# A change to a kernel

A Trainium2 kernel in raw Bass for eight cores. Each change is traced through the code before it is run; then its result is given, and at the end why.

## The inputs

From the reference program:

~~~python
D_MODEL = 1024
BATCH = 8
SEQ = 2048
DEPTH = 4
N_MIXERS = 3
N_A_LAYERS = (DEPTH + 2) // 3
N_B_LAYERS = (DEPTH + 1) // 3
N_C_LAYERS = DEPTH // 3
A_CHUNK = 128
A_GROUPS = 8
A_WIDTH = 3 * D_MODEL
A_GROUP_DIM = A_WIDTH // A_GROUPS
B_WIDTH = D_MODEL
B_WINDOWS = (2, 4, 8, 16)
B_GROUPS = len(B_WINDOWS)
B_GROUP_DIM = B_WIDTH // B_GROUPS
C_WIDTH = D_MODEL
C_KERNEL = 31
MLP_HIDDEN = 4 * D_MODEL
EPS = 1e-6
kernel_name = "interleaved_gmlp_pool_conformer_trunk"
def setup_inputs(seed: int = 0) -> dict:
    key = jax.random.key(seed)
    ks = iter(jax.random.split(key, 32))
    def nrm(shape, scale):
        return jax.random.normal(next(ks), shape, jnp.float32) * scale
    def gain(shape, noise=0.05):
        return 1.0 + nrm(shape, noise)
    na, nb, nc = N_A_LAYERS, N_B_LAYERS, N_C_LAYERS
    return {
        "x": nrm((BATCH, SEQ, D_MODEL), 1.0),
        "norm_mix": gain((DEPTH, D_MODEL)),
        "norm_mlp": gain((DEPTH, D_MODEL)),
        "norm_final": gain((D_MODEL,)),
        "a_w_in": nrm((na, D_MODEL, 2 * A_WIDTH), D_MODEL ** -0.5),
        "a_b_in": nrm((na, 2 * A_WIDTH), 0.01),
        "a_vn_g": gain((na, A_WIDTH)),
        "a_vn_b": nrm((na, A_WIDTH), 0.01),
        "a_w_s": nrm((na, A_GROUPS, A_CHUNK, A_CHUNK), A_CHUNK ** -0.5),
        "a_b_s": gain((na, A_GROUPS, A_CHUNK), 0.1),
        "a_w_out": nrm((na, A_WIDTH, D_MODEL), A_WIDTH ** -0.5),
        "b_w_in": nrm((nb, D_MODEL, B_WIDTH), D_MODEL ** -0.5),
        "b_w_grp": nrm((nb, B_GROUPS, B_GROUP_DIM, B_GROUP_DIM), B_GROUP_DIM ** -0.5),
        "b_b_grp": nrm((nb, B_GROUPS, B_GROUP_DIM), 0.01),
        "b_scale": gain((nb, B_WIDTH), 0.1),
        "b_w_out": nrm((nb, B_WIDTH, D_MODEL), B_WIDTH ** -0.5),
        "c_w_in": nrm((nc, D_MODEL, 2 * C_WIDTH), D_MODEL ** -0.5),
        "c_w_dw": nrm((nc, C_KERNEL, C_WIDTH), C_KERNEL ** -0.5),
        "c_b_dw": nrm((nc, C_WIDTH), 0.01),
        "c_ln_g": gain((nc, C_WIDTH)),
        "c_ln_b": nrm((nc, C_WIDTH), 0.01),
        "c_w_out": nrm((nc, C_WIDTH, D_MODEL), C_WIDTH ** -0.5),
        "m_w1": nrm((DEPTH, D_MODEL, MLP_HIDDEN), D_MODEL ** -0.5),
        "m_w2": nrm((DEPTH, MLP_HIDDEN, D_MODEL), MLP_HIDDEN ** -0.5),
    }
~~~

## The kernel

This version passes the check below. Parts that the changes do not touch are left out, as marked.

~~~python
import numpy as np
from contextlib import ExitStack
import concourse.bass as bass
import concourse.mybir as mybir
from concourse.bass_utils import run_bass_kernel_spmd
F32 = mybir.dt.float32
F32R = mybir.dt.float32r
BF16 = mybir.dt.bfloat16
AF = mybir.ActivationFunctionType
ALU = mybir.AluOpType
DSIZE = {F32: 4, F32R: 4, BF16: 2}
D = 1024
KC = 8
AW = 3072
ACJ = 24
# ... lines 16 to 24 left out
    def add(name, ncols):
        nonlocal n
        cols[name] = n
        n += ncols
# ... lines 29 to 32 left out
    for ia in range(2):
# ... lines 34 to 55 left out
    for ia in range(2):
# ... lines 57 to 66 left out
class Res:
    live = []
    def __init__(self, lo=None, hi=None):
        self.lo, self.hi = lo, hi
        self.w = set()
        self.r = set()
        self.subs = []
        self.dead = False
        if lo is not None:
            keep = []
            for o in Res.live:
                if o.lo < hi and lo < o.hi:
                    self.r |= o.used()
                    o.kill()
                    if o.lo < lo:
                        keep.append(Res._rest(o, o.lo, lo))
                    if o.hi > hi:
                        keep.append(Res._rest(o, hi, o.hi))
                else:
                    keep.append(o)
            keep.append(self)
            Res.live = keep
    def used(self):
        u = self.w | self.r
        for x in self.subs:
            u |= x.used()
        return u
    def kill(self):
        self.dead = True
        for x in self.subs:
            x.kill()
    @staticmethod
    def _rest(o, lo, hi):
        n = Res()
        n.lo, n.hi, n.r, n.dead = lo, hi, o.used(), True
        return n
    def split(self, n):
        l = []
        for _ in range(n):
            x = Res()
            x.w, x.r = set(self.w), self.used()
            l.append(x)
        self.subs += l
        return l
# ... lines 111 to 115 left out
class Bank(Res):
    def __init__(self):
        super().__init__()
        self.refs = []
        self.phys = None
    def v(self, f=lambda t: t[:]):
        return Lazy(self, f)
def _r(a):
    return a.get() if isinstance(a, Lazy) else a
def I(_method, *args, **kwargs):
    return lambda e: getattr(e, _method)(*[_r(a) for a in args], **{k: _r(v) for k, v in kwargs.items()})
# ... lines 127 to 133 left out
class Sched:
# ... lines 135 to 143 left out
    def dma_key(self, name):
        self.dma_keys.append(name)
        return name
    def op(self, eng, fns, rd=(), wr=(), cost=0.1, dma=None, nbytes=0, table=None, after=(), tag="", port=False, lat=None):
        if not isinstance(fns, (list, tuple)):
            fns = [fns]
        o = Op()
        o.i, o.eng, o.fns, o.cost, o.dma, o.nbytes, o.table, o.tag = len(self.ops), eng, fns, cost, dma, nbytes, table, tag
        o.lat = self.DMA_LAT if lat is None else lat
        o.port = port or (eng == "pool" and dma is None)
        deps = set(after)
        banks = []
        for r in rd:
            assert not r.dead, tag
            deps |= r.w
        for r in wr:
            assert not r.dead, tag
            deps |= r.used()
        for r in rd:
            r.r.add(o.i)
        for r in wr:
            r.w = {o.i}
            r.r = set()
            r.subs = []
        for r in list(rd) + list(wr):
            if isinstance(r, Bank) and r not in banks:
                banks.append(r)
                r.refs.append(o.i)
        deps.discard(o.i)
        o.deps, o.banks = deps, banks
        self.ops.append(o)
        return o.i
# ... lines 176 to 283 left out
    def emit(self, block, banks):
# ... lines 285 to 335 left out
        def play(eng):
            def body(e):
# ... lines 338 to 341 left out
                for lst, o in plan[eng]:
# ... lines 343 to 349 left out
                    o.fns[-1](e).then_inc(sems[o.pos], 1 if o.dma is None else 16)
# ... lines 351 to 363 left out
def c_pe(n, cols=512):
    return n * (cols * 0.4167 + 1.5) * 1e-3 if cols >= 256 else n * 0.06
def c_act(n=512):
    return 0.19 + n / 1250.0
def c_dve(n=512, mode=1):
    return 0.155 + n / (960.0 * mode)
def c_pool(n=512):
    return 0.2 + n / 470.0
NSLOT = 5
SLOT_ELEMS = 4096
NSQ = 3
KB = 1024
HT_OFF = 0
SM_OFF = 70 * KB
def build_program(S, layers, final):
    assert S % 512 == 0
    NT = S // 512
    nc = bass.Bass("TRN2", target_bir_lowering=False)
    es = ExitStack()
    Res.live = []
    sc = Sched(nc, es)
    kinds = sorted(set(l % 3 for l in layers))
    dram = {}
    def din(name, shape):
        dram[name] = nc.dram_tensor(name, list(shape), F32, kind="ExternalInput").ap()
    din("x", (NT, 128, KC, 512))
    din("pvec", (128, NPCOL))
    if 0 in kinds:
        din("a_w_in", (2, 12, 128, 4096))
# ... lines 393 to 399 stand in the diff
        din("b_w_out", (1, 2, 128, 4096))
    if 2 in kinds:
        assert S == 2048
        din("c_w_in", (1, 4, 128, 4096))
        din("c_taps", (1, 4, 128, 32 * 48))
        din("c_b_dw", (D,))
        din("c_w_out", (1, 2, 128, 4096))
        x_spill = nc.dram_tensor("x_spill", [NT, 128, 5, 512], F32, kind="Internal").ap()
    if layers:
        din("m_w1", (4, 16, 128, 2048))
        din("m_w2", (4, 16, 128, 2048))
    out_d = nc.dram_tensor("out", [NT, 128, KC, 512], F32, kind="ExternalOutput").ap()
    top = nc.sbuf_usable_end
    cur = [(nc.sbuf_base + 31) // 32 * 32]
    used = {}
    def place(name, shape, dt, off, nres):
        used[name] = used.get(name, 0) + 1
# ... lines 417 to 420 left out
    def pers(name, shape, dt, nres=1):
        t, rs, size = place(name, shape, dt, cur[0], nres)
# ... lines 423 to 425 left out
    xT, x_r = pers("xT", (128, KC, S), F32, KC * NT)
    x_part = {}
    def xr(kc, tt, cs=slice(0, 512)):
        return x_part[(kc, tt, cs.start)] if cs.stop - cs.start < 512 else x_r[kc * NT + tt]
    xs = lambda kc, tt: xT[:, kc, tt * 512:(tt + 1) * 512]
    ring = []
# ... lines 432 to 443 left out
    for i in range(NSQ):
        t, (r,) = pers(f"sq{i}", (128, 512), F32)
        sqb.append((t, nc.alloc_sbuf_tensor_at(f"sqr{i}", [128, 512], F32R, offset=r.lo), r))
    sacc, (sacc_r,) = pers("sacc", (128, 512), F32)
    acc1, (acc1_r,) = pers("acc", (128, 512), F32R)
    rsb = [pers(f"rs{i}", (128, 512), F32) for i in range(2)]
    Z0 = cur[0]
    def zone(name, shape, dt, off, nres=1):
        return place(name, shape, dt, Z0 + off, nres)[:2]
    def xzone(name, shape, dt, off, nres=1):
        assert off + int(np.prod(shape[1:])) * DSIZE[dt] <= 5 * 4 * S
        return place(name, shape, dt, X_OFF + 3 * 4 * S + off, nres)[:2]
    if layers:
        m_pre = nc.dram_tensor("m_pre", [2, 16, 128, 2048], BF16, kind="Internal").ap()
        pre_r = [[Res() for _ in range(16)] for _ in range(2)]
# ... lines 459 to 472 stand in the diff
        n = a * b // parts
        rs = r.split(parts) if parts > 1 else [r]
# ... lines 475 to 481 stand in the diff
        return sc.op("sp", I("dma_start", out=out, in_=in_), rd=rd, wr=wr, cost=0.06, dma=sc.dma_key(name),
                     nbytes=nbytes, after=after, tag=name)
    sp_dma("params", pv[:], dram["pvec"], wr=[pv_res], nbytes=128 * NPCOL * 4)
    first_x = []
    def load_x(tt, qs=range(4), after=()):
        for q in qs:
            o = sp_dma(f"x{tt}_{q}", xT[:, 2 * q:2 * q + 2, tt * 512:(tt + 1) * 512], dram["x"][tt, :, 2 * q:2 * q + 2, :],
                       wr=[xr(2 * q, tt), xr(2 * q + 1, tt)], nbytes=128 * 4096, after=after)
            first_x.append(o)
    load_x(0)
    if not layers or layers[0] % 3:
        for tt in range(1, NT):
# ... lines 494 to 507 left out
    def sum_squares(tt, acc, acc_r, eng="pool", after=(), cs=slice(0, 512), order=range(KC), run=None):
# ... lines 509 to 526 left out
    def warm(n, after=()):
        bk = Bank()
        sc.op("pe", [MM(bk.v(lambda t: t[:, 0:128]), sel[:], sel[:], True, True) for _ in range(n)], rd=[sel_res], wr=[bk], cost=c_pe(n, 128),
              after=after, tag="warm")
    def rms(tt, dst=None, mode="pool", cs=slice(0, 512), after=()):
# ... lines 532 to 535 left out
        bk = Bank()
        n = cs.stop - cs.start
        if mode == "pe" and n == 128:
            for kc in range(0, KC, 2):
                _, sq, sq_r = next_sq()
# ... lines 541 to 549 left out
        if mode == "pe":
            for kc in range(KC):
                _, sq, sq_r = next_sq()
# ... lines 553 to 569 left out
    def rmsnorm_steps(tt, gcol, hT, hr, mode="pool", rs=None, after=(), order=range(KC)):
        rs, rs_r = rs or rms(tt, None, mode, after=after)
        yield
        for k, kc in enumerate(order):
            sc.op("dve", I("scalar_tensor_tensor", out=hT[:, kc, :], in0=xs(kc, tt),
                           scalar=pv[:, gcol + kc:gcol + kc + 1], in1=rs, op0=ALU.mult, op1=ALU.mult),
                  rd=[xr(kc, tt), rs_r, pv_res], wr=[hr[kc]], cost=c_dve(), port=True, tag="hT")
            if k % 2:
                yield
    def run_all(steps):
        for _ in steps or ():
            pass
    def rmsnorm(*args, **kwargs):
        run_all(rmsnorm_steps(*args, **kwargs))
    def add_to_x(dc, tt, bk, cs=slice(0, 512)):
        sc.op("dve", I("tensor_tensor", out=xs(dc, tt)[:, cs], in0=bk.v(lambda t, cs=cs: t[:, cs]), in1=xs(dc, tt)[:, cs], op=ALU.add),
              rd=[bk], wr=[xr(dc, tt, cs)], cost=c_dve(cs.stop - cs.start), tag="xadd")
    def add_both(dc, tt, bk):
        out = xT[:, dc, tt * 512:(tt + 2) * 512].rearrange("p (a c) -> p a c", a=2)
        sc.op("dve", I("tensor_tensor", out=out, in0=bk.v(lambda t: t[:].unsqueeze(1).broadcast_to([128, 2, 512])), in1=out, op=ALU.add),
              rd=[bk], wr=[xr(dc, tt), xr(dc, tt + 1)], cost=c_dve(1024), tag="xadd")
    def add_pool(dc, tt, bk, tmp):
        t, r = tmp
        sc.op("act", I("activation", out=t, in_=bk.v(), func=AF.Copy), rd=[bk], wr=[r], cost=c_act(), tag="xcopy")
        sc.op("pool", I("tensor_tensor", out=xs(dc, tt), in0=xs(dc, tt), in1=t, op=ALU.add), rd=[r], wr=[xr(dc, tt)], cost=c_pool(),
              port=True, tag="xaddp")
# ... lines 596 to 607 stand in the diff
        h, hn, rst, A = {}, {}, {}, {}
        first = [True]
        pn = [22]
        rsx_ = []
        H = {}
# ... lines 613 to 619 stand in the diff
            t, (r,) = zone("m_t", (128, 512), BF16, off)
            return t, r
        def prep(tt, mode):
            if raw_first and tt < 2:
                h[tt] = mix_h4(tt)
                hT, hr = h[tt]
                for kc in range(KC):
                    scale_x(kc, tt, gcol, hT[:, kc, :], [hr[kc]], "act")
                rst[tt] = rms(tt, None, mode)
                yield
                hn[tt] = mix_h4(tt + 2)
            else:
                if tt == 2:
                    rsx_.append(zone("m_rsx", (128, 512), F32, POOL_OFF + POOL_N * KB))
                rs = rms(tt, (rsx_[0][0][:], rsx_[0][1][0]) if tt >= 2 else None, mode, after=hold if tt == 1 else ())
# ... lines 635 to 649 stand in the diff
                                 cost=0.75, dma=key, nbytes=512 * 2048, tag="load", lat=LOAD_LAT)
            w_ops.append(last_load[0])
            return (t,) + views(t, r)
        def load_pre(kind, idx):
            t, r, key = take_slot()
            v, vr = views(t, r)
            sc.op("pool", I("dma_start", out=t[:, 512:2048], in_=dram["m_w%d" % (kind + 1)][l, idx, :, 512:2048], max_dma_last_dim=8192),
                  wr=[vr[k] for k in QUADS[1:4]], cost=0.75, dma=key, nbytes=512 * 1536, tag="load", lat=LOAD_LAT)
# ... lines 658 to 669 stand in the diff
                      wr=[pre_r[kind][idx]], cost=0.06, dma=st_key[slot_of(t)], nbytes=256 * 2048, tag="keep", lat=LOAD_LAT)
        def square(bk, p, b, i, k):
            a, ar = A[(p, b, i, k)] = tile()
            sc.op("act", I("activation", out=a[:], in_=bk.v(), func=AF.Square), rd=[bk], wr=[ar], cost=c_act(), tag="sqr")
        def relu(bk):
            sc.op("act", I("activation", out=bk.v(), in_=bk.v(), func=AF.Relu), wr=[bk], cost=c_act(), tag="relu")
        def G1(p, b, i):
            if p:
                G1s(p, b, i)
                return
            t_, v, vr = load_raw("m_w1", b * 4 + i)
            if b:
                h.update(hn)
                hn.clear()
                rst.clear()
            w = four(v)
# ... lines 686 to 718 left out
        def G1s(p, b, i):
            w, wr_ = load_pre(0, b * 4 + i)
            a, f, e, g = Bank(), Bank(), Bank(), Bank()
            def prod(bk, hk, wk, start):
                mm = MM if start else MORE
                sc.op("pe", [mm(bk.v(), w[wk][:, k, :], H[hk][0][:, k, :], start and k == 0, k == 3) for k in range(4)],
                      rd=[wr_[wk]] + H[hk][1], wr=[bk], cost=c_pe(4), tag="W1")
# ... lines 726 to 757 left out
        def G2(p, b, d):
# ... lines 759 to 761 left out
            if p:
                w, wr_ = load_pre(1, b * 4 + d)
            else:
                t_, v, wr_ = load_raw("m_w2", b * 4 + d)
# ... lines 766 to 770 left out
            def prod(bk, ak, wk, start, outs):
                mm = MM if start else MORE
                ts = [A[(p, b, i, ak)] for i in range(H_BLK)]
                sc.op("pe", [mm(bk.v(), w[wk][:, i, :], ts[i][0][:], start and i == 0, i == H_BLK - 1) for i in range(H_BLK)],
                      rd=[wr_[wk]] + [r for _, r in ts], wr=[bk], cost=c_pe(4), tag="W2")
                if len(outs) == 2:
                    add_both(*x12, bk)
                elif relief and ak in relief:
                    xn[0] += 1
                    add_pool(*outs[0], bk, xtemp[xn[0] % len(xtemp)])
                else:
                    add_to_x(*outs[0], bk)
# ... lines 783 to 789 left out
        def plain_block(p, b):
            ws = [load_raw("m_w2", b * 4 + d)[1:] for d in range(4)]
            ws = [(four(v), r) for v, r in ws]
            for t in range(2):
                tt = 2 * p + t
                parts = ((0, 512),)
                if t:
                    parts = ((0, 256), (256, 384), (384, 512))
                    for dc in range(KC):
                        rs = xr(dc, tt).split(3)
                        x_part.update(((dc, tt, c[0]), r) for c, r in zip(parts, rs))
                for p0, p1 in parts:
                    cs = slice(p0, p1)
                    for dc in range(KC):
                        bk = Bank()
                        w, wr_ = ws[dc % 4]
                        for n in range(2):
                            wk = f"W{n + 1}{dc // 4 + 1}"
# ... lines 808 to 827 left out
        early = [prep(tt, "dve" if raw_first and tt == 0 else "pool") for tt in range(2)]
# ... lines 829 to 835 left out
        for tt in hn:
            hT, hr = hn[tt]
            rs, rs_r = rst[tt]
            for kc in range(KC):
# ... lines 840 to 845 left out
                else:
                    sc.op("dve", I("scalar_tensor_tensor", out=hT[:, kc, :], in0=xs(kc, tt), scalar=pv[:, gcol + kc:gcol + kc + 1],
                                   in1=rs, op0=ALU.mult, op1=ALU.mult), rd=[xr(kc, tt), rs_r, pv_res], wr=[hr[kc]], cost=c_dve(),
                          port=True, tag="hT")
# ... lines 850 to 881 left out
        while work:
            step()
        if not last and nxt:
            for tt in (2, 3):
                run_all(nxt.after_steps(tt))
                run_all(nxt.late_steps(tt))
    def mix_h4(tt):
        return zone(f"mh{tt}", (128, KC, 512), BF16, 8 * KB * tt, KC)
    hall = nc.alloc_sbuf_tensor_at("hall", [128, KC, S], BF16, offset=Z0)
    def mix_hall(tt):
        return hall[:, :, tt * 512:(tt + 1) * 512], [Res(Z0 + kc * 2 * S + tt * 1024, Z0 + kc * 2 * S + tt * 1024 + 1024) for kc in range(KC)]
    class MixA:
# ... lines 894 to 904 stand in the diff
                yield
        def after_steps(self, tt):
            if tt == 0:
                self.h[tt] = mix_h(tt)
                yield from rmsnorm_steps(tt, self.gcol, *self.h[tt], rs=self.rs0)
        def late_steps(self, tt):
            return ()
        def setup(self, off, after=()):
            ia = self.ia
# ... lines 914 to 916 left out
            wsr = nc.alloc_sbuf_tensor_at(f"a_wsr{ia}", [128, 8, 128], F32R, offset=ws_r.lo)
            bs, (bs_r,) = zone("a_bs", (128, 8, 128), F32, off + 4 * KB)
            sp_dma(f"a_ws{ia}", ws[:], dram["a_w_sT"][ia], wr=[ws_r], nbytes=128 * 4096, after=after)
            sp_dma(f"a_bs{ia}", bs[:], dram["a_b_s"][ia].partition_broadcast(128), wr=[bs_r], nbytes=128 * 4096, after=after)
# ... lines 921 to 933 left out
        def body(self, first, early, hold):
            ia, h = self.ia, self.h
            v, v_r = zone("a_v", (128, 4, AW), BF16, 22 * KB, 24)
# ... lines 937 to 939 left out
            UOFF = 46 * KB
# ... lines 941 to 944 left out
            def vr(tt, c, vp):
# ... lines 946 to 953 left out
            late_u = [None]
            if first:
# ... lines 956 to 958 left out
                sc.op("pool", I("dma_start", out=brow[0:1, :], in_=dram["a_bv"][ia:ia + 1, :], max_dma_last_dim=8192), wr=[br_r], cost=0.75,
                      dma=sc.dma_key("a_brow"), nbytes=4 * AW, tag="bv")
# ... lines 961 to 990 left out
            def load_v(vp, parts=1, after=()):
                return load_w("a_w_in", ia, 6 + vp, (8, 512), after=after, parts=parts) + (parts,)
            def V(tt, vp, slot):
                hT, hr = raw.get(tt) or h[tt]
                wv, wvr, parts = slot
                bks = [Bank() for c in range(4)]
                for q in range(parts):
                    ks = range(q * KC // parts, (q + 1) * KC // parts)
                    for c in range(4):
                        sc.op("pe", [MM(bks[c].v(), hT[:, kc, c * 128:(c + 1) * 128], wv[:, kc, :], kc == 0, kc == KC - 1)
                                     for kc in ks], rd=[wvr[q] if parts > 1 else wvr] + [hr[kc] for kc in ks], wr=[bks[c]],
                              cost=c_pe(len(ks)), tag="V")
                for c in range(4):
                    bk = bks[c]
                    bs = bvb[:, vp * 512:(vp + 1) * 512]
                    if tt in raw:
                        sc.op("dve", I("scalar_tensor_tensor", out=bk.v(), in0=bk.v(), scalar=r4[:, tt, c, 0:1], in1=bs,
                                       op0=ALU.mult, op1=ALU.add), rd=[bv_r[vp], r4_r[tt]], wr=[bk], cost=c_dve(), tag="vbias")
                    else:
                        sc.op("dve", I("tensor_tensor", out=bk.v(), in0=bk.v(), in1=bs, op=ALU.add),
                              rd=[bv_r[vp]], wr=[bk], cost=c_dve(), tag="vbias")
                    sc.op("act", I("activation", out=vs(tt, c, vp, 0, 512), in_=bk.v(), func=AF.Gelu_apprx_tanh),
                          rd=[bk], wr=[vr(tt, c, vp)], cost=c_act(), table="gelu", tag="gelu")
                    sc.op("dve", I("bn_stats", out=st[:, tt % 2, c, vp, :], in_=vs(tt, c, vp, 0, 512)),
                          rd=[vr(tt, c, vp)], wr=[st_r[tt % 2 * 24 + c * 6 + vp]], cost=c_dve(), tag="bn")
# ... lines 1016 to 1038 left out
            def SP(tt, cj):
# ... lines 1040 to 1047 left out
                sc.op("dve", I("scalar_tensor_tensor", out=v4, in0=v4, scalar=pv[:, self.vgcol + cj:self.vgcol + cj + 1],
                               in1=Sm[:, cj:cj + 1, :].broadcast_to([128, 4, 128]), op0=ALU.mult, op1=ALU.add),
                      rd=[S_r[cj], pv_res], wr=[bk], cost=c_dve(560), tag="gate")
                sc.op("dve", I("tensor_tensor", out=uT[:, cj, :], in0=bk.v(), in1=uT[:, cj, :], op=ALU.mult),
                      rd=[bk], wr=[u_r[cj]], cost=c_dve(), tag="ug")
            def free_x(q):
                for kc in (2 * q, 2 * q + 1):
                    for t2 in range(2, NT):
                        x_r[kc * NT + t2] = Res(X_OFF + (kc * NT + t2) * 2048, X_OFF + (kc * NT + t2 + 1) * 2048)
            def USP(tt):
                lag = 3
                wu = wur = None
                for cj in range(ACJ + lag):
                    if cj < ACJ:
                        if cj % 4 == 0:
                            wu, wur = load_w("a_w_in", ia, cj // 4, (8, 512))
                            if first and max(pair, default=0) < tt + 1 < NT and tt not in pair and cj // 4 < 4:
                                load_x(tt + 1, (cj // 4,), [last_load[0]])
# ... lines 1066 to 1078 stand in the diff
                            wt, wr_ = sl[q // 2]
                            o = sc.op("pe", [MM(bk.v(), wt[:, cj % 12, dci * 128:(dci + 1) * 128], uT[:, cj, :], cj == 0, cj == ACJ - 1)
                                             for cj in range(q * 6, q * 6 + 6)], rd=[wr_] + u_r[q * 6:q * 6 + 6],
                                      wr=[bk], cost=c_pe(6), tag="WO")
                        add_to_x(dcp * 2 + dci, tt, bk)
                        if mid and dcp * 2 + dci == 2:
                            mid([o])
            if first:
                w0 = load_v(0, 4, [[]] + [first_x[q:q + 1] for q in range(3)])
                V(0, 0, w0)
            if pair:
                w1 = load_v(1, 2, [first_x[3:4]] * 2)
                load_x(1, after=w_ops[-2:-1])
                start_tile(1)
                V(0, 1, w1)
                V(1, 0, w0)
                V(1, 1, w1)
                for vp in range(2, 6):
                    w = load_v(vp, 1, first_x[-2:-1])
                    third.append(last_load[0])
                    V(0, vp, w)
                    if vp == 5:
                        ST(0)
                        norm_raw(0)
                    V(1, vp, w)
            elif first:
                for vp in range(1, 6):
                    V(0, vp, load_v(vp))
                    third.append(last_load[0])
                ST(0)
                norm_raw(0)
# ... lines 1110 to 1116 stand in the diff
                    uT, u_r = zone("a_uT", (128, ACJ, 512), BF16, UOFF, ACJ)
                if pair and tt == 0:
# ... lines 1119 to 1135 stand in the diff
            self.gcol = PCOLS[f"norm_mix{l}"]
            self.h = [None] * NT
            self.rs = {}
        def norm(self, tt):
            self.h[tt] = mix_h(tt)
            rmsnorm(tt, self.gcol, *self.h[tt], rs=self.rs.get(tt))
        def pre_steps(self, tt):
            self.rs[tt] = rms(tt)
            yield
        def after_steps(self, tt):
            if tt < 2:
                self.h[tt] = mix_h(tt)
                yield from rmsnorm_steps(tt, self.gcol, *self.h[tt], rs=self.rs[tt])
# ... lines 1149 to 1154 left out
        def setup(self, off):
# ... lines 1156 to 1160 left out
            wgs, wgs_r, _ = take_slot()
# ... lines 1162 to 1175 left out
            for hh in range(2):
                w_, wr_ = wo[hh]
# ... lines 1178 to 1185 left out
            for hh in range(2):
                w_, wr_ = wo[hh]
                for j in range(4):
                    dc = hh * 4 + j
# ... lines 1190 to 1193 left out
        def body(self, first, early, hold):
            W = self.W
# ... lines 1196 to 1211 left out
            def S1(tt):
                hT, hr = h[tt]
                for hh in range(2):
                    w_, wr_ = load_w("b_w_in", 0, hh, (8, 512))
# ... lines 1216 to 1261 left out
            def S2(tt):
                for dc in range(KC):
                    bk = Bank()
                    hh = dc // 4
# ... lines 1266 to 1294 left out
    class MixC:
# ... lines 1296 to 1303 left out
        def pre_steps(self, tt):
            run, (run_r,) = rsb[tt]
            self.pre[tt] = (run, run_r)
            for k, kc in enumerate(KORDER[:-1]):
                sq, sq_r = (run, run_r) if k == 0 else next_sq()[::2]
                sc.op("act", I("activation", out=sq[:], in_=xs(kc, tt), func=AF.Square), rd=[xr(kc, tt)], wr=[sq_r], cost=c_act(), tag="sq")
                if k:
                    sc.op("pool", I("tensor_tensor", out=run[:], in0=run[:], in1=sq[:], op=ALU.add), rd=[sq_r], wr=[run_r], cost=c_pool(),
                          port=True, tag="sqadd")
                if k % 2:
                    yield
        def after_steps(self, tt):
# ... lines 1316 to 1321 left out
            sp_dma(f"spill{tt}", x_spill[tt], xT[:, 3:8, tt * 512:(tt + 1) * 512], rd=[xr(kc, tt) for kc in range(3, 8)],
                   nbytes=128 * 5 * 2048)
# ... lines 1324 to 1339 left out
        def body(self, first, early, hold):
# ... lines 1341 to 1364 left out
            ub = []
# ... lines 1366 to 1401 left out
            early = []
# ... lines 1403 to 1438 left out
            def conv(i, k, b, T_, yt, yt_r):
# ... lines 1440 to 1448 left out
                last_pe[0] = sc.op("pe", fns, rd=[tr, yr], wr=[bk], cost=c_pe(12, 128), tag="conv")
                Q, first_c, _ = stages[i]
                c1 = k * 64 + b * 32
                c0 = c1 - first_c
                u, u_r = ub[i]
                cut = ((0, 4), (4, 16)) if i == len(stages) - 1 else ((0, 16),)
                for p0, p1 in cut:
                    sc.op("dve", I("tensor_tensor", out=u[:, p0:p1, c0:c0 + 32],
                                   in0=bk.v(lambda t_, p0=p0, p1=p1: t_[:].rearrange("p (c q) -> p q c", q=16)[:, p0:p1, :]),
                                   in1=bdw[0][0][:, Q * 256 + c1:Q * 256 + c1 + 32].unsqueeze(1).broadcast_to([128, p1 - p0, 32]),
                                   op=ALU.add), rd=[bk] + bdw[0][1], wr=[u_r[c0 // 32 * len(cut) + (p0 > 0)]], cost=c_dve(32 * (p1 - p0)), tag="cu")
            def ur(i, q):
                u_r = ub[i][1]
                return u_r[q >= 4::2] if i == len(stages) - 1 else u_r
            def bn(i, q):
# ... lines 1464 to 1469 stand in the diff
            cms = {}
            built = {}
            def build(i, j):
                Q = stages[i][0]
                built[(i, j)] = taps(*units[i][j], *cms[Q], "dve" if j % 4 == 3 or i > 2 and j % 2 else "pool")
            for i, (Q, c0, nc_) in enumerate(stages):
                if c0 == 0:
                    w, wr_ = load_w("c_w_in", 0, Q, (8, 512))
                    cm, cm_r = load_w("c_taps", 0, Q, (1, 1536))
                    cms[Q] = (cm[:, 0, :], cm_r)
                if i == 1:
                    yt, yt_r = xregion()
                if i:
                    pQ, pc, pn = stages[i - 1]
                    transp(range(pc // 64, (pc + pn) // 64), y[min(pQ, 1)][0], y[min(pQ, 1)][1][pc // 64:(pc + pn) // 64], yt, yt_r)
                    if pn == 256:
                        u, (u_r,) = zone(f"c_u{pQ}", (128, 16, 256), F32, U_OFF[pQ] * KB, 1)
                        ub.append((u, u_r.split(8)))
# ... lines 1488 to 1497 stand in the diff
                    pu = units[i - 1]
                    for j in range(len(pu)):
                        at.setdefault(2 + j // 2 * 3, []).append(j)
# ... lines 1501 to 1506 stand in the diff
                        conv(i - 1, *pu[j], built[(i - 1, j)], yt, yt_r)
                    if 0 < i < 4 and s >= 16 - n_bn:
                        m = 16 // n_bn
                        for q in range(m * (s - 16 + n_bn), m * (s - 15 + n_bn)):
                            bn(i - 1, q)
            for j in range(2):
                build(4, j)
            transp((3,), y[1][0], y[1][1][3:4], yt, yt_r, halves=True)
            sc.op("act", I("activation", out=rr[:, 0:1], in_=rr[:, 0:1], func=AF.Silu), rd=[yt_r[3][0]], wr=[rr_r], cost=0.2, table="silu", tag="touch")
            wo = [load_w("c_w_out", 0, hh, (8, 512)) for hh in range(2)]
# ... lines 1517 to 1519 left out
            u, (u_r,) = zone("c_u3b", (128, 16, 64), F32, U_OFF[3] * KB, 1)
            ub.append((u, u_r.split(4)))
# ... lines 1522 to 1533 left out
            for i in range(2):
                t, r, _ = take_slot()
# ... lines 1536 to 1547 left out
            def normed(qg, Q):
                z, z_r = zb[qg % 2]
                zt_, zt_r = zt[qg % 2]
                for q4 in range(4):
                    q = qg * 4 + q4
                    for i in (Q,) if Q < 3 else (3, 4):
                        _, c0, n = stages[i]
                        o = z[:, q4, Q * 256 + c0:Q * 256 + c0 + n]
                        u, u_r = ub[i][0], ur(i, q)
# ... lines 1557 to 1573 left out
            def cwo(qg, dc, bk, k0, k1):
                w, wr_ = wo[dc // 4]
# ... lines 1576 to 1584 left out
            for Q in range(4):
                normed(0, Q)
                for kc in (2 * Q, 2 * Q + 1):
                    for dc in range(5):
                        cwo(0, dc, bks[dc], kc, kc + 1)
            stats(1)
            for dc in range(5):
                cadd(0, dc, bks[dc])
            for qg in range(4):
                if qg + 1 < 4:
                    for Q in range(4):
                        normed(qg + 1, Q)
                    if qg + 2 < 4:
                        stats(qg + 2)
                for dc in range(0 if qg else 5, KC):
                    bk = Bank()
# ... lines 1601 to 1607 stand in the diff
    sc.dma_key("out")
    def store(tt, cs=slice(0, 512)):
        n = cs.stop - cs.start
        rs = None
        if final:
            rs = rms(tt, None, "pe" if n == 128 else "dve" if tt == NT - 2 else "pool", cs)
        parts = n < 512
        if final and parts:
            for kc in range(KC):
                scale = pv[:, gain_f + kc:gain_f + kc + 1]
                sc.op("act", I("activation", out=xs(kc, tt)[:, cs], in_=xs(kc, tt)[:, cs], func=AF.Copy, scale=scale), rd=[pv_res],
                      wr=[xr(kc, tt, cs)], cost=c_act(n), tag="xg")
# ... lines 1620 to 1645 left out
        for tt in range(NT):
# ... lines 1647 to 1655 left out
def tiles(w, rows, cols):
    L, K, N = w.shape
    w = w.reshape(L, K // (128 * rows), rows, 128, N // cols, cols).transpose(0, 4, 1, 3, 2, 5)
    return w.reshape(L, -1, 128, rows * cols)
def in_maps_for(inp, x_shards, layers, final):
    f = lambda k: np.asarray(inp[k], dtype=np.float32)
    kinds = set(l % 3 for l in layers)
    shared = {"pvec": build_pvec(inp)}
    if 0 in kinds:
        shared["a_w_in"] = tiles(f("a_w_in"), 8, 512)
# ... lines 1666 to 1672 stand in the diff
        shared["b_w_out"] = tiles(f("b_w_out"), 8, 512)
    if 2 in kinds:
        w = f("c_w_in").reshape(1, D, 2, 4, 256).transpose(0, 1, 3, 2, 4).reshape(1, D, 2 * D)
        shared["c_w_in"] = tiles(w, 8, 512)
        wdw = f("c_w_dw")[0]
        taps = np.zeros((16, 8, 128, 3, 16), dtype=np.float32)
        for s in range(16):
            for j in range(3):
                for q in range(16):
                    lag = 16 * j + q - s
                    if 0 <= lag < CK:
                        taps[s, :, :, j, q] = wdw[CK - 1 - lag].reshape(128, 8).T
        shared["c_taps"] = taps.reshape(1, 128, 4, 32 * 48).transpose(0, 2, 1, 3)
        shared["c_b_dw"] = f("c_b_dw")[0]
        shared["c_w_out"] = tiles(f("c_w_out"), 8, 512)
# ... lines 1688 to 1693 left out
    shared = {k: np.ascontiguousarray(v) for k, v in shared.items()}
# ... lines 1695 to 1702 left out
def kernel(**inputs):
    x = np.asarray(inputs["x"], dtype=np.float32)
    layers = [0, 1, 2, 3]
# ... lines 1706 to 1709 left out
~~~

## The check

Each version is built for the chip and then run in the instruction-level simulator with its race detector on. The run must end, and the outputs must be finite and agree with the reference within bounds. A version can fail by a data race, a semaphore race, a deadlock, NaN or inf, wrong values, a read of memory that it has not written, or a refusal by the build. The simulator fills memory that was never written with NaN and refuses most reads of bytes that still belong to an earlier tile.

## Change 1, to the kernel above

~~~diff
--- before.py
+++ after.py
@@ -393,7 +393,8 @@
         din("a_bv", (2, AW))
         din("a_w_sT", (2, 128, 8, 128))
         din("a_b_s", (2, 8, 128))
-        din("a_w_out", (2, 8, 128, 3072))
+        din("a_w_out", (1, 8, 128, 3072))
+        din("a_w_out7", (12, 128, 2048))
     if 1 in kinds:
         din("b_w_in", (1, 2, 128, 4096))
         din("b_w_grpT", (1, 1, 128, 2048))
@@ -459,14 +460,36 @@
         st_key = [sc.dma_key(f"st{i}") for i in range(NSLOT)]
         pre_key = [sc.dma_key(f"pre{i}") for i in range(NSLOT)]
         slot_of = lambda t: [q[0] for q in ring].index(t)
+    a_wp = nc.dram_tensor("a_wp", [4, 7, 128, 1536], BF16, kind="Internal").ap()
+    wp_r = [[Res() for _ in range(3)] for _ in range(4)]
+    pc_key = [sc.dma_key(f"pc{i}") for i in range(NSLOT)]
+    lent = []
+    makes = []
+    def lend_slot():
+        lent.append(take_slot() + (sc.dma_key(f"unit{len(lent)}"), sc.dma_key(f"unit_out{len(lent)}")))
+    def next_unit(after):
+        if makes:
+            d, b = makes.pop(0)
+            lent.append(lent.pop(0))
+            t, r, _, key, out_key = lent[-1]
+            v, vr = views(t, r)
+            sc.op("pool", I("dma_start", out=t[:, 0:2048], in_=dram["a_w_out7"][d * 3 + b], max_dma_last_dim=8192), wr=[vr[k] for k in QUADS[:4]],
+                  cost=0.75, dma=key, nbytes=512 * 2048, after=after, tag="unit", lat=LOAD_LAT)
+            wsums(t, v, vr)
+            sc.op("sp", I("dma_start", out=a_wp[d, :, :, b * 512:(b + 1) * 512].rearrange("k p c -> p k c"),
+                          in_=t[:, 512:4096].rearrange("p (k c) -> p k c", k=7)), rd=[vr[k] for k in QUADS[1:]], wr=[wp_r[d][b]],
+                  cost=0.06, dma=out_key, nbytes=256 * 3584, tag="keep", lat=LOAD_LAT)
     banks = [es.enter_context(nc.psum_tensor(f"bank{i}", [128, 512], F32)) for i in range(8)]
+    LOAD_LAT = 5.0
     ring_n = [0]
     last_load = [None]
     w_ops = []
     def take_slot():
-        i = ring_n[0] % NSLOT
-        ring_n[0] += 1
-        return ring[i]
+        while True:
+            i = ring_n[0] % NSLOT
+            ring_n[0] += 1
+            if ring[i][0] not in [x[0] for x in lent]:
+                return ring[i]
     def load_w(name, idx, blk, view, after=(), parts=1):
         a, b = view
         t, r, key = take_slot()
@@ -475,7 +498,7 @@
         for i in range(parts):
             last_load[0] = sc.op("pool", I("dma_start", out=t[:, i * n:(i + 1) * n], in_=dram[name][idx, blk, :, i * n:(i + 1) * n],
                                            max_dma_last_dim=8192), wr=[rs[i]], cost=0.75,
-                                 dma=key if i == 0 else sc.dma_key(f"{name}_{idx}_{blk}_{i}"), nbytes=512 * n, after=after[i] if parts > 1 and after else after, tag="load")
+                                 dma=key if i == 0 else sc.dma_key(f"{name}_{idx}_{blk}_{i}_{ring_n[0]}"), nbytes=512 * n, after=after[i] if parts > 1 and after else after, tag="load")
             w_ops.append(last_load[0])
         return t[:, 0:a * b].rearrange("p (a b) -> p a b", a=a), rs if parts > 1 else r
     def sp_dma(name, out, in_, rd=(), wr=(), nbytes=0, after=()):
@@ -596,12 +619,27 @@
     def mix_h(i):
         return zone(f"hT{i}", (128, KC, 512), BF16, HT_OFF + 8 * KB * (i % 2), KC)
     H_BLK = 4
-    LOAD_LAT = 5.0
     RELIEF = ("A11", "A12")
     POOL_OFF = 32 * KB
     POOL_N = 53
     def c_fast(n=512):
         return 0.18 + n / 1900.0
+    QUADS = ("W12", "W11", "W21", "W22", "T1", "n3", "n2", "T4")
+    def comb(out, o_r, x, x_r, y, y_r, op, n=512):
+        rs = [r for l in (x_r, y_r) for r in l if r not in o_r]
+        sc.op("dve", I("tensor_tensor", out=out, in0=x, in1=y, op=op), rd=rs, wr=o_r,
+              cost=c_fast(n), port=True, tag="comb")
+    def views(t, r):
+        v = {k: t[:, j * 512:(j + 1) * 512] for j, k in enumerate(QUADS)}
+        return v, dict(zip(QUADS, r.split(8)))
+    def four(v):
+        return {k: v[k].rearrange("p (i c) -> p i c", i=4) for k in v}
+    def wsums(t, v, vr):
+        comb(v["T1"], [vr["T1"]], v["W12"], [vr["W12"]], v["W11"], [vr["W11"]], ALU.subtract)
+        comb(t[:, 2560:3584].rearrange("p (a c) -> p a c", a=2), [vr["n3"], vr["n2"]],
+             v["W22"].unsqueeze(1).broadcast_to([128, 2, 512]), [vr["W22"]],
+             t[:].rearrange("p (a b c) -> p a b c", a=2, b=4)[:, :, 0, :], [vr["W12"], vr["T1"]], ALU.add, 1024)
+        comb(v["T4"], [vr["T4"]], v["W21"], [vr["W21"]], v["n2"], [vr["n2"]], ALU.subtract)
     def mlp(l, nxt, last):
         gcol = PCOLS[f"norm_mlp{l}"]
         raw_first = l % 3 == 2
@@ -613,7 +651,6 @@
         h_off = HT_OFF + 16 * KB * raw_first
         sn, xn = [0], [0]
         xtemp = []
-        QUADS = ("W12", "W11", "W21", "W22", "T1", "n3", "n2", "T4")
         def tile():
             off = POOL_OFF + pn[0] % POOL_N * KB
             pn[0] += 1
@@ -635,15 +672,6 @@
                 yield
                 h[tt] = mix_h4(tt ^ 2 if raw_first else tt)
                 yield from rmsnorm_steps(tt, gcol, *h[tt], rs=rs)
-        def comb(out, o_r, x, x_r, y, y_r, op, n=512):
-            rs = [r for l in (x_r, y_r) for r in l if r not in o_r]
-            sc.op("dve", I("tensor_tensor", out=out, in0=x, in1=y, op=op), rd=rs, wr=o_r,
-                  cost=c_fast(n), port=True, tag="comb")
-        def views(t, r):
-            v = {k: t[:, j * 512:(j + 1) * 512] for j, k in enumerate(QUADS)}
-            return v, dict(zip(QUADS, r.split(8)))
-        def four(v):
-            return {k: v[k].rearrange("p (i c) -> p i c", i=4) for k in v}
         def load_raw(name, idx):
             t, r, key = take_slot()
             last_load[0] = sc.op("pool", I("dma_start", out=t[:, 0:2048], in_=dram[name][l, idx], max_dma_last_dim=8192), wr=[r],
@@ -658,12 +686,6 @@
             sc.op("pool", I("dma_start", out=t[:, 2048:4096], in_=m_pre[kind, idx], max_dma_last_dim=8192), rd=[pre_r[kind][idx]],
                   wr=[vr[k] for k in QUADS[4:]], cost=0.75, dma=pre_key[slot_of(t)], nbytes=256 * 2048, tag="pre", lat=LOAD_LAT)
             return four(v), vr
-        def wsums(t, v, vr):
-            comb(v["T1"], [vr["T1"]], v["W12"], [vr["W12"]], v["W11"], [vr["W11"]], ALU.subtract)
-            comb(t[:, 2560:3584].rearrange("p (a c) -> p a c", a=2), [vr["n3"], vr["n2"]],
-                 v["W22"].unsqueeze(1).broadcast_to([128, 2, 512]), [vr["W22"]],
-                 t[:].rearrange("p (a b c) -> p a b c", a=2, b=4)[:, :, 0, :], [vr["W12"], vr["T1"]], ALU.add, 1024)
-            comb(v["T4"], [vr["T4"]], v["W21"], [vr["W21"]], v["n2"], [vr["n2"]], ALU.subtract)
         def keep(kind, idx, t, vr):
             if not (last and kind and idx >= 12):
                 sc.op("sp", I("dma_start", out=m_pre[kind, idx], in_=t[:, 2048:4096]), rd=[vr[k] for k in QUADS[4:]],
@@ -894,11 +916,12 @@
         def __init__(self, l, ia):
             self.ia = ia
             self.gcol = PCOLS[f"norm_mix{l}"]
+            self.seven = 2 in layers and l > 2
             self.bucol, self.vgcol, self.vbcol = PCOLS[f"a_bu{ia}"], PCOLS[f"a_vng{ia}"], PCOLS[f"a_vnb{ia}"]
             self.h = [None] * NT
-        def norm(self, tt, after=(), mode="pool"):
+        def norm_steps(self, tt, after=(), mode="pool"):
             self.h[tt] = mix_h(tt)
-            rmsnorm(tt, self.gcol, *self.h[tt], mode=mode, after=after)
+            yield from rmsnorm_steps(tt, self.gcol, *self.h[tt], mode=mode, after=after)
         def pre_steps(self, tt):
             if tt == 0:
                 self.rs0 = rms(tt)
@@ -1066,13 +1089,76 @@
                         U_group(tt, cj, wu, wur)
                     if cj >= lag:
                         SP(tt, cj - lag)
+                        if self.seven and (cj - lag) % 8 == 7:
+                            usums((cj - lag) // 8)
                     if pair and tt == 1 and cj >= lag and (cj - lag) % 8 == 7:
                         q = (cj - lag) // 8
                         free_x(q)
                         load_x(2, (q,))
+            A = {}
+            def usums(b):
+                k = slice(8 * b, 8 * b + 4), slice(8 * b + 4, 8 * b + 8)
+                r = [[q.split(2) for q in u_r[x]] for x in k]
+                for t in range(2):
+                    for n in range(2):
+                        A[("A%d%d" % (t + 1, n + 1), b)] = uT[:, k[n], 256 * t:256 * t + 256], [q[t] for q in r[n]]
+                for c, o in enumerate(("S1", "m2", "n4")):
+                    A[(o, b)] = v[:, c, 1024 * b:1024 * b + 1024].rearrange("p (i c) -> p i c", i=4), v_r[c * 6 + 2 * b:c * 6 + 2 * b + 2]
+                A[("m3", b)] = A[("A21", b)]
+                for o, x, y in (("S1", "A21", "A22"), ("m2", "A11", "S1"), ("m3", "A21", "A11"), ("n4", "A12", "m2")):
+                    comb(A[(o, b)][0], A[(o, b)][1], *A[(x, b)], *A[(y, b)], ALU.subtract, 1024)
+            def WO7(tt, steps):
+                half = lambda t: t[:, 0:256]
+                place = [None, 0]
+                def piece(d, wk):
+                    j = place[1] % 2
+                    place[1] += 1
+                    if j == 0:
+                        t, r, key = take_slot()
+                        place[0] = t, r.split(2), key
+                    t, rs, key = place[0]
+                    o = sc.op("pool", I("dma_start", out=t[:, j * 1536:(j + 1) * 1536], in_=a_wp[d, QUADS.index(wk) - 1], max_dma_last_dim=8192),
+                              rd=wp_r[d], wr=[rs[j]], cost=0.75, dma=key if j == 0 else pc_key[slot_of(t)], nbytes=256 * 1536, tag="load")
+                    w_ops.append(o)
+                    last_load[0] = o
+                    return t[:, j * 1536:(j + 1) * 1536].rearrange("p (b i c) -> p b i c", b=3, i=4), rs[j]
+                def prod(bk, ak, wk, start):
+                    w, wr_ = piece(d, wk)
+                    for b in range(3):
+                        x, x_r = A[(ak, b)]
+                        mm = MM if start else MORE
+                        sc.op("pe", [mm(bk.v(half), w[:, b, i, :], x[:, i, :], start and b + i == 0, b == 2 and i == 3) for i in range(4)],
+                              rd=[wr_] + x_r, wr=[bk], cost=c_pe(4, 256), tag="WO")
+                def add(bk, n, t):
+                    dc = d + 4 * n
+                    out = xs(dc, tt)[:, 256 * t:256 * t + 256] if t < 2 else xs(dc, tt).rearrange("p (a c) -> p a c", a=2)
+                    x = bk.v(half) if t < 2 else bk.v(lambda q: q[:, 0:256].unsqueeze(1).broadcast_to([128, 2, 256]))
+                    sc.op("dve", I("tensor_tensor", out=out, in0=x, in1=out, op=ALU.add), rd=[bk], wr=[xr(dc, tt)],
+                          cost=c_dve(256 if t < 2 else 512), tag="xadd")
+                for e in steps:
+                    next(e)
+                for d in range(4):
+                    a, f, e, g = Bank(), Bank(), Bank(), Bank()
+                    prod(a, "A11", "W11", True)
+                    add(a, 0, 0)
+                    prod(f, "A12", "W21", True)
+                    add(f, 0, 0)
+                    prod(e, "m3", "n3", True)
+                    add(e, 1, 1)
+                    prod(a, "m2", "n2", False)
+                    add(a, 0, 1)
+                    prod(g, "n4", "W22", True)
+                    add(g, 1, 0)
+                    prod(e, "A22", "T4", False)
+                    add(e, 0, 1)
+                    prod(a, "S1", "T1", False)
+                    add(a, 1, 2)
+                    if d == 2:
+                        for q in steps:
+                            run_all(q)
             def WO(tt, mid=None):
                 for dcp in range(4):
-                    sl = [load_w("a_w_out", ia, dcp * 2 + hh, (12, 256)) for hh in range(2)]
+                    sl = [load_w("a_w_out", 0, dcp * 2 + hh, (12, 256)) for hh in range(2)]
                     for dci in range(2):
                         bk = Bank()
                         for q in range(4):
@@ -1110,7 +1196,7 @@
             for tt in range(NT):
                 if not first or tt not in (pair or (0,)):
                     for vp in range(6):
-                        V(tt, vp, load_v(vp))
+                        V(tt, vp, load_v(vp, 2 if self.seven and tt and vp == 0 else 1))
                     ST(tt)
                 if tt == 0:
                     self.setup(UOFF, after=third[:1])
@@ -1119,17 +1205,22 @@
                     ST(1)
                 USP(tt)
                 mid = None
+                steps = []
                 if pair and tt == 0:
                     norm_raw(1)
                 elif pair and tt == 1:
                     load_x(2, (3,), after=last_sp)
-                    mid = lambda after: self.norm(2, after=after, mode="dve")
+                    mid = lambda after: run_all(self.norm_steps(2, after=after, mode="dve"))
                 elif tt + 1 < NT:
-                    self.norm(tt + 1, after=[late_u[0]])
+                    steps = [self.norm_steps(tt + 1, after=[late_u[0]])]
                 else:
-                    for e in early:
-                        run_all(e)
-                WO(tt, mid)
+                    steps = early
+                if self.seven:
+                    WO7(tt, steps)
+                else:
+                    for q in steps:
+                        run_all(q)
+                    WO(tt, mid)
     class MixB:
         W = 528
         def __init__(self, l):
@@ -1464,6 +1555,13 @@
                 sc.op("dve", I("bn_stats", out=st[:, q, i, :], in_=ub[i][0][:, q, :]), rd=ur(i, q), wr=[st_r[q]], cost=c_dve(stages[i][2]), tag="cbn")
             y[0] = zone("c_y0", (128, 32, 16, 8), BF16, 70 * KB, 4)
             U_OFF = (32, 54, 70, 0)
+            UNIT_AT = (2, 6, 10, 14), (2, 6, 10), (2,), (2, 10), ()
+            if 3 in layers:
+                makes.extend((d, b) for d in range(4) for b in range(3))
+                lend_slot()
+                lend_slot()
+                for _ in range(2):
+                    next_unit(())
             stages = [(0, 0, 256), (1, 0, 256), (2, 0, 256), (3, 0, 192), (3, 192, 64)]
             units = [[(k, b) for k in range(c0 // 64, (c0 + nc_) // 64) for b in range(2)] for Q, c0, nc_ in stages]
             yt = yt_r = None
@@ -1488,10 +1586,12 @@
                     else:
                         norm_bufs = [b[2] for b in sqb] + [sacc_r, acc1_r, rsb[0][1][0]]
                         assert all(a.hi == b.lo for a, b in zip(norm_bufs, norm_bufs[1:]))
-                        lent = Res()
+                        lent_r = Res()
                         for b in norm_bufs:
-                            lent.r |= b.used()
-                        ub.append((nc.alloc_sbuf_tensor_at("c_u3a", [128, 16, 192], F32, offset=norm_bufs[0].lo), lent.split(6)))
+                            lent_r.r |= b.used()
+                        ub.append((nc.alloc_sbuf_tensor_at("c_u3a", [128, 16, 192], F32, offset=norm_bufs[0].lo), lent_r.split(6)))
+                if i == 3 and lent:
+                    lent.pop(0)
                 yb, yr = y[min(Q, 1)]
                 at = {}
                 if i:
@@ -1501,6 +1601,8 @@
                 n_bn = 4
                 for s in range(16):
                     proj(Q, c0, nc_, s, w, wr_, yb, yr[c0 // 64:(c0 + nc_) // 64])
+                    if s in UNIT_AT[i]:
+                        next_unit(())
                     for j in at.get(s, ()):
                         if (i - 1, j) not in built:
                             build(i - 1, j)
@@ -1601,7 +1703,9 @@
                     cwo(qg, dc, bk, 0, KC)
                     cadd(qg, dc, bk)
             for b in norm_bufs:
-                b.r |= lent.used()
+                b.r |= lent_r.used()
+            assert not makes
+            lent.clear()
     for j in range(16):
         sc.op("pool", I("memset", invc[:, j:j + 1], 1.0 / (j + 1)), wr=[invc_r])
     gain_f = PCOLS["norm_final"]
@@ -1666,7 +1770,9 @@
         shared["a_bv"] = f("a_b_in")[:, AW:]
         shared["a_w_sT"] = f("a_w_s").transpose(0, 3, 1, 2)
         shared["a_b_s"] = f("a_b_s")
-        shared["a_w_out"] = tiles(f("a_w_out"), 12, 256)
+        shared["a_w_out"] = tiles(f("a_w_out")[:1], 12, 256)
+        w = f("a_w_out")[1].reshape(3, 2, 4, 128, 2, 4, 128).transpose(5, 0, 3, 1, 4, 2, 6)
+        shared["a_w_out7"] = w.reshape(12, 128, 4, 512)[:, :, [1, 0, 2, 3]].reshape(12, 128, 2048)
     if 1 in kinds:
         shared["b_w_in"] = tiles(f("b_w_in"), 8, 512)
         shared["b_w_grpT"] = tiles(f("b_w_grp").transpose(0, 1, 3, 2).reshape(1, D, 256), 8, 256)
~~~

### Trace

1. Hunks in order.
- `a_w_out` shrinks to one layer; `a_w_out7` (12,128,2048) is new.
- DRAM `a_wp` [4,7,128,1536], `wp_r`, `pc_key`, `lent`, `makes`, `lend_slot`, `next_unit` are new.
- `take_slot` skips lent slots. Part keys gain `ring_n[0]`.
- `comb`, `views`, `four`, `wsums` and `QUADS` move outward; `LOAD_LAT` moves up.
- MixA: `seven`, `norm_steps`, `usums` (uT halves, v chunks 0 to 2), `WO7`, a two-part first V load, and `steps`.
- MixC: two slots lent, 12 units made, one slot returned at i == 3, `lent` renamed `lent_r`.
- Host: the layout of `a_w_out7`.

2. Host layout. K = 3072 becomes (b 3, khalf 2, i 4, p 128) and N = 1024 becomes (nhalf 2, d 4, c 128). `transpose(5, 0, 3, 1, 4, 2, 6)` gives d, b, p, khalf, nhalf, i, c. As (12,128,4,512) the quads are W11, W12, W21, W22, and `[1, 0, 2, 3]` makes W12, W11, W21, W22, which is `QUADS[:4]`. Row d*3+b matches `dram["a_w_out7"][d * 3 + b]`. Each 512 is (i, c). It agrees.

3. Unit sums. T1 = W12-W11. The pair comb adds W22 to quad 0 (W12) and quad 4 (T1): n3 = W22+W12, n2 = W22+W12-W11. T4 = W21-n2. The store takes `t[:, 512:4096]`, seven quads from W11 on, into k = 0..6; `QUADS.index(wk) - 1` gives W11 0, W21 1, W22 2, T1 3, n3 4, n2 5, T4 6. Widths are 7*512 = 3584, and b*512 tiles 1536. The view (b 3, i 4, c) leaves c = 128.

4. Do the seven products give the right result? S1 = A21-A22, m2 = A11-A21+A22, m3 = A21-A11, n4 = A12-m2.
C11 = A11W11 + A12W21.
C21 = A11W11 + m2n2 + m3n3 + A22T4: A11 cancels, A21 keeps W11, and A22 keeps n2+T4 = W21. `e` already holds m3n3 when `add(e, 0, 1)` runs, and `a` holds P1+m2n2 at `add(a, 0, 1)`.
C12 = a + S1T1 + n4W22: A11 gives W22+W12-W22 = W12, A12 gives W22, A21 and A22 cancel.
C22 = a + S1T1 + m3n3: A11 cancels, A21 keeps W12, A22 keeps W22.
`add(e, 1, 1)` runs before T4 is accumulated, as needed. The algebra holds.

5. Is A21 overwritten too early? m3 is written in place, third in the list. S1 read A21 before, and n4 reads only A12 and m2. No product names A21. In place, `rs` drops the output's own Res, while `wr` takes `used()`, which includes the earlier S1 read and the ug write. Closed.

6. Do S1, m2 and n4 destroy live v? For b = 0, `usums` follows SP(7), and columns 0:1024 of v are those of cj 0..7. For b = 1 it follows SP(15), for b = 2 SP(23) with columns 2048:3072. Res indices c*6+2b and +1 cover exactly 1024 columns in 512-wide pieces. The SP and `vs`/`vr` lines are left out, so the exact chunk reads are not visible; the gate's per-cj indexing supports this. Next tile's gelu writes carry `wr=[vr(...)]`, hence wait for the WO products, which list these Res as read. The last tile's `early` steps place `mix_h4(0)` and `mix_h4(1)` at 0 to 16 KiB, below v at 22 KiB.

7. uT halves. `q.split(2)` copies the writer and registers subs, so a later write to `u_r[cj]` collects readers of both halves through `used()`. Shapes: uT slice (128,4,256), v view (128,4,256). Matmul moving width is 256, output `t[:, 0:256]` in one bank, 1 KiB.

8. PSUM accumulation. The starting product uses start only at b + i == 0 and stop at b == 2, i == 3, so 12 matmuls form one group. The Trainium skill's PSUM page says `first_mm` clears the bits of the whole bank on the written quadrants; each bank here holds one group, and the unwritten half is never read. MORE continues after a DVE read; `wr=[bk]` makes it wait for that read. Live banks per d are a, f, e, g plus one or, on the last tile, two for `rms`, within eight; phys assignment is left out.

9. Units by hand. `makes` holds 12. Two run at the start, then 4, 3, 1, 2 and 0: total 12, so `assert not makes` passes. Slots alternate by rotation; at i == 3 one is popped and the last two units share the other. The second load on a slot writes fresh split Res whose `r` includes the earlier store of the same slot, so load, sums and store on one slot are serial. Hence `unit_out` never has two DMAs in flight. The DMA page of the Trainium skill warns about two in-flight DMAs on one semaphore; this ordering answers it.

10. Does the loss of two slots clobber MixC weights? Stale readers would not assert, so program order matters. Free slots a, b, c: w0 = a, cm0 = b, w1 = c, cm1 = a, w2 = b, cm2 = c, w3 = a, cm3 = b. Stage 1 needs cm0 (b) and w1 (c): intact. Builds of stage 0 are at s = 2, 5, 8, 11, all before w2 goes into b. Stage 2 needs cm1 (a), w2 (b): intact. Stage 3 needs cm2 (c), w3 (a). Stage 4 needs w3 (a) and cm3 (b): no load occurs. After `build(4, j)` come two `c_w_out` loads and two further takes, four slots; one was returned, so four are free and distinct. It fits exactly. Takes in left-out lines cannot be judged.

11. `a_wp` read. `rd=wp_r[d]` holds all three stores for d, written in the layer-2 mixer, well before layer 3. Pieces are 28 per tile, two per slot, on the slot key and `pc_key`. A slot's next turn splits r, whose `used()` holds readers of both halves, and each piece is read by `prod`, so both keys are quiet by then. The SP store is bf16 to bf16 without a cast; the f32 load casts on the Pool queue, which the DMA page allows. `a_wp` is DRAM on both paths.

12. Steps and names. `next(e)` runs `rms` up to the first yield; the rest runs at d == 2, before the next tile's V. `place` is local to WO7 and `zone` closes over the outer one. `load_v(0, 2)` gives parts = 2, `after=()` stays empty, and the key with `ring_n[0]` is new for tiles 1, 2 and 3. Semaphore growth is 5+4+3 = 12; the total cannot be formed.

13. Weighing. No certain fault appears. The riskiest access is reuse of ring slots in MixC with only three free; the rotation in step 10 closes it. The remaining doubt lies in bf16 rounding of differences and in left-out lines. The forecast is a pass.

Verdict before the run: it passes the check (chance of passing: 86 in 100).

### Result

The version passed the check.

## Why change 1 passed

A near version failed with a semaphore race:

~~~text
SemaphoreRace: PE (I-28771) waits for semaphore $109 D_ring4 >= 944, which can be met by Pool (I-2888) (incremented it to 944) and also by Pool (I-2889) (incremented it to 960): on hardware the wait may pass after either.
~~~

From that version to this one:

~~~diff
--- before.py
+++ after.py
@@ -463,4 +463,5 @@
     a_wp = nc.dram_tensor("a_wp", [4, 7, 128, 1536], BF16, kind="Internal").ap()
     wp_r = [[Res() for _ in range(3)] for _ in range(4)]
+    pc_key = [sc.dma_key(f"pc{i}") for i in range(NSLOT)]
     lent = []
     makes = []
@@ -1118,5 +1119,5 @@
                     t, rs, key = place[0]
                     o = sc.op("pool", I("dma_start", out=t[:, j * 1536:(j + 1) * 1536], in_=a_wp[d, QUADS.index(wk) - 1], max_dma_last_dim=8192),
-                              rd=wp_r[d], wr=[rs[j]], cost=0.75, dma=key, nbytes=256 * 1536, tag="load")
+                              rd=wp_r[d], wr=[rs[j]], cost=0.75, dma=key if j == 0 else pc_key[slot_of(t)], nbytes=256 * 1536, tag="load")
                     w_ops.append(o)
                     last_load[0] = o
~~~

The place where this could most easily have broken is the piece loads in `WO7`. Two pieces share a ring slot (`j` 0 and 1), and a product on PE needs only one of them, so PE waits for one DMA while the other may still be in flight. The near version gave both `dma=key`.

Its message names two Pool increments of `D_ring4`, to 944 and to 960, that can each meet PE's wait for 944. 944 is 59·16 and 960 is 60·16, so they are consecutive DMAs. Likely they are the `j == 0` and `j == 1` pieces of one slot, since only the key of the second piece differs between the versions.

This version has `dma=key if j == 0 else pc_key[slot_of(t)]`, so each half counts on its own semaphore. Reuse is closed by `r.split(2)`: each new half starts with `self.used()`, which holds the PE readers of both old halves. Those readers waited for their own DMAs, so neither key has a load in flight when the slot is refilled.

The deciding rule comes from the message, and the Trainium skill's DMA page agrees: two DMAs in flight on one semaphore let a wait for the earlier one's count pass before the earlier has landed. The page supports the same hazard on a chip; no chip run is shown.

The trace in hindsight. The forecast was right. Step 11 decided it: "on the slot key and `pc_key`", with `used()` carrying the readers of both halves; step 9 makes the same argument for the unit slots. Recounted: 7 products for 4 values of `d` give 28 pieces on 14 slot turns; units are 2+4+3+1+2 = 12; new keys are 5+4+3 = 12. Step 6 rested on the omitted `vs` and `vr` lines, step 8 on the omitted bank assignment and on `MORE`, and step 10 on omitted lines that might take slots. The pass settles those doubts, the rounding doubt and the semaphore total for the check only. Step 13 names MixC slot reuse as riskiest, while the near failure lay in the piece keys of step 11.

To carry over. When a change puts two DMA loads into one ring slot and consumers wait for each half separately, check that each half has its own semaphore, or that the second load is ordered after the first has landed or after the waits for it, and that a refill depends on the readers of both halves.
